# A change to a kernel

A Trainium2 kernel in raw Bass. Each change is traced through the code before it is run; then its result is given, and at the end why.

## The inputs

From the reference program:

~~~python
D_MODEL = 2048
BATCH = 1
SEQ = 256
DEPTH = 1
MOBA_HEADS = 8
MOBA_HEAD_DIM = 128
MOBA_WIDTH = MOBA_HEADS * MOBA_HEAD_DIM
MOBA_BLOCK = 256
MOBA_TOPK = 3
MOBA_Q_CHUNK = 64
PARTIAL_ROPE_DIM = MOBA_HEAD_DIM // 4
MLA_HEADS = 8
MLA_NOPE_DIM = 128
MLA_ROPE_DIM = 64
MLA_V_DIM = 128
MLA_Q_RANK = 512
MLA_KV_RANK = 256
MLA_WIDTH = MLA_HEADS * MLA_V_DIM
MLA_Q_BLOCK = 128
ROPE_THETA = 500000.0
D_FF = -(-8 * D_MODEL // (3 * 256)) * 256
EPS = 1e-6
N_BRANCHES = 2
IN_SIZES = (MOBA_WIDTH, MOBA_WIDTH, MOBA_WIDTH, MLA_Q_RANK, MLA_KV_RANK, MLA_ROPE_DIM, N_BRANCHES * D_MODEL)
IN_COLS = sum(IN_SIZES)
GLA_HEADS = 4
GLA_DK = 128
GLA_DV = 256
GLA_RANK = 16
GLA_TAU = 16.0
GLA_CHUNK = 64
DIFF_HEADS = 4
DIFF_DQK = 128
DIFF_DV = 2 * DIFF_DQK
Q_BLOCK = 128
D_FF_2 = 5632
CONV_W = 3
GLA_QK = GLA_HEADS * GLA_DK
GLA_V = GLA_HEADS * GLA_DV
DIFF_QK = DIFF_HEADS * 2 * DIFF_DQK
DIFF_V = DIFF_HEADS * DIFF_DV
MIX_WIDTH = GLA_V + DIFF_V
IN_COLS_2 = sum(IN_SPLITS)
def setup_inputs(seed=0):
    out = dict(first_inputs(seed))
    for name, value in second_inputs(seed + 1).items():
        if name != "x":
            out[name + "_2"] = value
    return out
def setup_inputs(seed=0):
    import zlib
    import numpy as np
    out = dict(_drawn_inputs(seed))
    spreads = {}
    factors = {'attn_norm': 5.311,
     'q_norm': 8.0,
     'kv_norm': 8.0,
     'b_alpha_2': 2.754,
     'lambda_q1_2': 8.0,
     'conv_b_2': 4.983,
     'ffn_norm': 8.0}
    for name, (base, spread) in spreads.items():
        noise = np.random.default_rng([zlib.crc32(name.encode()), seed]).standard_normal(out[name].shape)
        drawn = base * np.exp(spread * noise) if base else spread * noise
        out[name] = __import__('jax').numpy.asarray(drawn.astype(out[name].dtype))
    for name, factor in factors.items():
        out[name] = (out[name] * factor).astype(out[name].dtype)
    return out
~~~

## The kernel

This version passes the check below. Parts that the changes do not touch are left out, as marked.

~~~python
from contextlib import ExitStack
import numpy as np
import concourse.bass as bass
from concourse import mybir
F32 = mybir.dt.float32
F32R = mybir.dt.float32r
I32 = mybir.dt.int32
U16 = mybir.dt.uint16
ALU = mybir.AluOpType
ACT = mybir.ActivationFunctionType
AX = mybir.AxisListType
ds = bass.ds
# ... lines 13 to 16 left out
CK = 2
# ... lines 18 to 23 left out
KD = D // P
DT = D // W
DFF = 5632
KF = DFF // P
# ... lines 28 to 61 left out
S_K = dict(out=(0, 3, 5), ffn=(0, 2, 4), ffn2=(0, 3, 5))
# ... lines 63 to 65 left out
D_RUNS = (D_S, D_S2)
E_AGAIN = (7, 11)
E_FORMS = tuple(sorted(D_S2[:4] + E_AGAIN))
PLACES = ((1, 0, 3, 5, 2, 4), (0, 1, 2, 4, 3, 5))
F_FIRST = 1
O_S = (3, 5)
E_S = ()
FD, FE, FF_, FG = 0, 1, 2, 3
class Pair:
    def __init__(self, no, run, stage, i, nk, forms, c0, g0, t0):
        self.no, self.run, self.stage, self.i, self.nk, self.forms = no, run, stage, i, nk, forms
# ... lines 77 to 80 left out
    def set(self, k):
        return self.g0 + self.forms.index(k)
# ... lines 83 to 137 left out
def two_blocks(nc, a, out):
    ctx = ExitStack()
    with ctx:
# ... lines 141 to 276 left out
        f_hi, f_lo, f_used = sem("f_hi"), sem("f_lo"), sem("f_used")
        t1_ok, t2_ok, t3_ok, t4_ok = sem("t1_ok"), sem("t2_ok"), sem("t3_ok"), sem("t4_ok")
        t_hi, t_lo, t_used = sem("t_hi"), sem("t_lo"), sem("t_used")
# ... lines 280 to 384 left out
        for run, stages_of in enumerate((("out", "ffn", "down"), ("ffn2", "down2"))):
            tile0 = PH[stages_of[0]][1]
            for stage in stages_of:
                first = F_FIRST if stage == "ffn2" else 0
                for i in range(first, dict(out=DT // 2, ffn=FT, ffn2=FT, down=DT // 2, down2=DT // 2)[stage]):
                    nk, forms = KD // CK, S_K.get(stage)
                    if stage in ("down", "down2"):
                        nk, forms = KF // CK, E_FORMS if stage == "down2" and i else D_RUNS[run]
                    elif i == first:
                        forms = dict(out=O_S, ffn=E_S, ffn2=S_K["ffn2"][1:])[stage]
                    p = Pair(sum(map(len, runs)), run, stage, i, nk, forms, c, g, tile0)
                    runs[run].append(p)
                    c, g = c + 2 * p.nk, g + len(p.forms)
# ... lines 398 to 402 left out
        ffn_b = run_b[3:-2]
# ... lines 404 to 426 left out
        def t_set(p, k):
            if p.wide:
                return tf[:, p.set(k) % 2], tf_raw[:, p.set(k) % 2]
# ... lines 430 to 450 left out
        def _(sp):
# ... lines 452 to 508 left out
            def beside_chunk(p, k, h):
                if p in ffn_b and (k, h) == (7, 0):
                    turn_plane(p.i - 1, 0, 0)
                if p in ffn_b and (k, h) == (7, 1):
                    turn_plane(p.i - 1, 0, 1)
                    turn_plane(p.i - 1, 1, 0)
                if (p in ffn_b[1:] or p is d0) and (k, h) == (0, 1):
# ... lines 516 to 562 left out
        def _(pe):
# ... lines 564 to 634 left out
            def plain(phase, k, x, n_pairs, sides=None, item=None):
                n0, t0, _, per = PH[phase]
# ... lines 637 to 644 left out
            def couple(phase, k, xs, n_pairs, hooks, sides=None, k0=(0, 0)):
                n0, t0, _, per = PH[phase]
# ... lines 647 to 737 left out
            for _ in range(WARM):
# ... lines 739 to 742 left out
            for _ in range(WARM // 2):
                nc.tensor.transpose(misf[1][:, 0:P], ident[:, :], ident[:, :])
            x_item(1)
            n0, t0, _, per = PH["qkv"]
# ... lines 747 to 779 left out
            n0, t0, _, per = PH["gate0"]
# ... lines 781 to 785 left out
            n0, t0, _, per = PH["ckv"]
            tile(Count(n0), 0, KD, xa, tiles_of(t0), t0 % 2, width=W_CKV,
                 hook={4: lambda: turn(i0, stg, 0)})
            n0, t0, _, per = PH["uq"]
# ... lines 790 to 795 left out
            n0, t0, _, per = PH["ukv"]
# ... lines 797 to 811 left out
            n0, t0, _, per = PH["gate1"]
# ... lines 813 to 821 left out
            n0, t0, _, per = PH["branch"]
# ... lines 823 to 871 left out
            def forms(p, k):
# ... lines 873 to 878 left out
            def strassen(p, k, begun):
                ca, cb, g = p.chunk(k, 0), p.chunk(k, 1), p.set(k)
                end = k == p.forms[-1]
# ... lines 882 to 888 left out
                form = forms(p, k)
# ... lines 890 to 930 left out
            for p in run_b:
                begun = set()
                for k in range(p.nk):
# ... lines 934 to 952 left out
                    if k in p.forms:
# ... lines 954 to 957 left out
            n0, t0, _, per = PH["in2a"]
# ... lines 959 to 977 left out
            n0, t0, _, per = PH["in2b"]
# ... lines 979 to 1056 left out
            n0, t0, _, per = PH["o2"]
# ... lines 1058 to 1083 left out
            n0, t0, _, per = PH["ffn2"]
# ... lines 1085 to 1088 left out
            for p in run_c:
                begun = set()
                for k in range(p.nk):
# ... lines 1092 to 1105 left out
                    if k in p.forms:
# ... lines 1107 to 1122 left out
        def _(act):
# ... lines 1124 to 1166 left out
            n0, t0, _, per = PH["qkv"]
# ... lines 1168 to 1243 left out
            n0, t0, _, per = PH["gate0"]
# ... lines 1245 to 1293 left out
            n0, t0, _, per = PH["gate1"]
# ... lines 1295 to 1337 left out
            def f_hi_of(p, k, h):
# ... lines 1339 to 1342 left out
                if k in p.forms and h == 1:
                    act.wait_ge(t3_ok, p.set(k) + 1)
                nc.scalar.activation(wf[:, f_slot[c], 0, :, :], wf_raw[:, f_slot[c], 1, :, :], ACT.Copy)\
                    .then_inc(f_hi, 1)
            def t_hi_of(p, k):
                tt, tr = t_set(p, k)
                act.wait_ge(t4_ok, p.set(k) + 1)
# ... lines 1350 to 1376 left out
            def p1_copy(p):
                act.wait_ge(t_used, p.set(p.forms[-1]) + 1)
# ... lines 1379 to 1384 left out
                elif p in ffn_b:
# ... lines 1386 to 1391 left out
            def first_chunks(p):
                f_hi_of(p, 0, 0)
                f_hi_of(p, 0, 1)
                if 0 in p.forms:
# ... lines 1396 to 1468 left out
            for p in ffn_b:
# ... lines 1470 to 1494 left out
            for p in (d0, d1):
                for k in range(2, p.nk):
# ... lines 1497 to 1499 left out
                    if p is d0 and k == 2:
                        gates_on(ffn_b[-1])
# ... lines 1502 to 1509 left out
                    if k in p.forms:
# ... lines 1511 to 1516 left out
            n0, t0, _, per = PH["in2a"]
# ... lines 1518 to 1709 left out
            for p in run_c[:n_ffn]:
# ... lines 1711 to 1735 left out
                if 0 in after.forms:
# ... lines 1737 to 1741 left out
            for k in range(2, e0.nk):
# ... lines 1743 to 1753 left out
                if k in e0.forms:
# ... lines 1755 to 1772 left out
            for k in range(2, e1.nk):
# ... lines 1774 to 1782 left out
                if k in e1.forms:
# ... lines 1784 to 1796 left out
        def _(dve):
# ... lines 1798 to 1872 left out
            n0, t0, _, per = PH["qkv"]
# ... lines 1874 to 1959 left out
            n0, t0, _, per = PH["gate0"]
# ... lines 1961 to 2017 left out
            n0, t0, _, per = PH["gate1"]
# ... lines 2019 to 2079 left out
            def sums(p, k):
                ca, cb, g = p.chunk(k, 0), p.chunk(k, 1), p.set(k)
                sa, sb, tr = f_slot[ca], f_slot[cb], t_set(p, k)[1]
                dve.wait_ge(f_in[sa], 16 * f_turn[ca])
                dve.wait_ge(f_in[sb], 16 * f_turn[cb])
                if not p.wide:
                    dve.wait_ge(t_used, g)
                elif g >= 2:
                    dve.wait_ge(t_used, g - 1)
                b11, b21 = (wf_raw[:, sa, 1, kk, :] for kk in range(2))
                b12, b22 = (wf_raw[:, sb, 1, kk, :] for kk in range(2))
                f1, f2, f4 = (tr[:, 1, f, :] for f in range(3))
                V.tensor_tensor(f1, b11, b12, ALU.add).then_inc(t1_ok, 1)
                V.tensor_tensor(b12, b12, b22, ALU.add).then_inc(t3_ok, 1)
                yield
                dve.wait_ge(t1_ok, g + 1)
                V.tensor_tensor(f2, f1, b22, ALU.add).then_inc(t2_ok, 1)
                dve.wait_ge(t2_ok, g + 1)
                V.tensor_tensor(f4, f2, b21, ALU.add).then_inc(t4_ok, 1)
                yield
            def f_lo_of(p, k, h):
                c = p.chunk(k, h)
                dve.wait_ge(f_hi, c + 1)
                V.tensor_tensor(wf[:, f_slot[c], 1, :, :], wf_raw[:, f_slot[c], 1, :, :],
                                wf[:, f_slot[c], 0, :, :].bitcast(F32), ALU.subtract).then_inc(f_lo, 1)
            def t_lo_of(p, k):
                tt, tr = t_set(p, k)
                dve.wait_ge(t_hi, p.set(k) + 1)
                V.tensor_tensor(tt[:, 1, :, :], tr[:, 1, :, :], tt[:, 0, :, :].bitcast(F32), ALU.subtract)\
                    .then_inc(t_lo, 1)
            def strassen(p, k):
                for _ in sums(p, k):
                    pass
                dve.wait_ge(t4_ok, p.set(k) + 1)
                f_lo_of(p, k, 0)
                f_lo_of(p, k, 1)
                t_lo_of(p, k)
            def middle(p):
                du, us = sums_of(p)
                dve.wait_ge(p1_out, p.no + 1)
                V.tensor_tensor(us[:, 0, :], misf[1][:, W:2 * W], du[:, 0, :], ALU.subtract).then_inc(v_ok, 1)
                dve.wait_ge(v_ok, p.no + 1)
                V.tensor_tensor(du[:, 1, :], misf[0][:, W:2 * W], us[:, 0, :], ALU.add).then_inc(x_ok, 1)
                V.tensor_tensor(us[:, 0, :], misf[1][:, 0:W], us[:, 0, :], ALU.add).then_inc(u_ok, 1)
            def middle_end(p):
                du, us = sums_of(p)
                dve.wait_ge(x_ok, p.no + 1)
                V.tensor_tensor(us[:, 1, :], misf[1][:, 0:W], du[:, 1, :], ALU.add).then_inc(y_ok, 1)
            def finish(p):
                du = sums_of(p)[0]
                out = stg if p is e0 else du
                dve.wait_ge(f_used, p.chunk(p.nk - 1, 0) + 1)
                if not p.forms:
                    for t in range(TT):
                        V.tensor_copy(du[:, t, :], acc[p.par][:, t, :]).then_inc(tile_sum, 1)
                    return
                dve.wait_ge(y_ok, p.no + 1)
                V.tensor_tensor(out[:, 0, :], acc[p.par][:, 0, :], du[:, 0, :], ALU.add).then_inc(tile_sum, 1)
                V.tensor_tensor(out[:, 1, :], acc[p.par][:, 1, :], du[:, 1, :], ALU.subtract).then_inc(tile_sum, 1)
            def finish_up(p):
                us = sums_of(p)[1]
                out = stg2 if p is e0 else us
                dve.wait_ge(f_used, p.chunk(p.nk - 1, 1) + 1)
                if not p.forms:
                    for t in range(TT):
                        V.tensor_copy(us[:, t, :], acc[1 - p.par][:, t, :]).then_inc(tile_sum, 1)
                    return
                for t in range(TT):
                    V.tensor_tensor(out[:, t, :], acc[1 - p.par][:, t, :], us[:, t, :], ALU.add).then_inc(tile_sum, 1)
            def gated_up(p):
                dve.wait_ge(gate_ok, p.i + 1)
                if p.i:
                    dve.wait_ge(planes_ok, 2 * p.i)
                dve.wait_ge(tile_sum, 4 * (p.no + 1))
                for t in range(TT):
                    V.scalar_tensor_tensor(stg[:, t, :], usum[:, t, :], rs_h[:, t:t + 1], dsum[:, t, :],
                                           ALU.mult, ALU.mult).then_inc(staged, 1)
            def new_strip(p, h):
                x, j = sums_of(p)[h], 2 * p.i + h
                dve.wait_ge(tile_sum, 4 * p.no + 2 * h + 2)
                for t in range(TT):
                    V.tensor_tensor(hres[:, t, j * W:(j + 1) * W], hres[:, t, j * W:(j + 1) * W], x[:, t, :], ALU.add)\
                        .then_inc(staged, 1)
            def ff_forms(m, run=0):
                for q, k in enumerate(D_RUNS[run]):
                    if k // 2 == m:
                        dve.wait_ge(ff_out, FT * run + m + 1)
                        a11, a21 = (ff_raw[:, 2 * k, t * P:(t + 1) * P] for t in range(2))
                        a12, a22 = (ff_raw[:, 2 * k + 1, t * P:(t + 1) * P] for t in range(2))
                        d = a21
                        e, f, g = (ef_raw[:, q, 1, j, :] for j in range(3))
                        if run:
                            d, e, f, g = (ef4_raw[:, q, 1, j, :] for j in range(4))
                        chain.step(V.tensor_tensor(e, a21, a22, ALU.subtract))
                        chain.step(V.tensor_tensor(d, a21, a11, ALU.subtract))
                        chain.step(V.tensor_tensor(f, a22, d, ALU.subtract))
                        V.tensor_tensor(g, a12, f, ALU.subtract).then_inc(ef_sum, 1)
            def ff_split_lo(m, run=0):
                dve.wait_ge(hi_side, (i2, PH["ffn2"][2])[run] + m + 1)
                V.tensor_tensor(ff_lo[:, 4 * m:4 * m + 4, :], ff_raw[:, 4 * m:4 * m + 4, :],
                                ff_hi[:, 4 * m:4 * m + 4, :].bitcast(F32), ALU.subtract).then_inc(side, 1)
                for q, k in enumerate(D_RUNS[run]):
                    if k // 2 == m:
                        dve.wait_ge(ef_hi, len(D_S) * run + q + 1)
                        dst, src = (ef4, ef4_raw) if run else (ef, ef_raw)
                        V.tensor_tensor(dst[:, q, 1, :, :], src[:, q, 1, :, :], dst[:, q, 0, :, :].bitcast(F32),
                                        ALU.subtract).then_inc(ef_lo, 1)
            def x2_lo(j, pair):
                side_lo(i3 + j, xb, 4 * j, [gfin[:, 4 * j + q:4 * j + q + 1] for q in range(4)], pair=pair)
            i3 = PH["down"][2]
            def h_lo(j):
# ... lines 2191 to 2208 stand in the diff
            results(Count(F_OLD), -1)
            mix(Count(odd + 2 * (DT - 1)), D + (DT - 1) * W, lambda: f_lo_of(out0, 0, 1))
            x_form_lo("out", 0)
            f_lo_of(out0, 1, 0)
            f_lo_of(out0, 1, 1)
            x_form_lo("out", 1)
            f_lo_of(out0, 2, 0)
            f_lo_of(out0, 2, 1)
            side_lo(i1 - 1, xa, 4 * (DT - 1))
            strassen(out0, 3)
            x_forms("out", 2)
            f_lo_of(out0, 4, 0)
            f_lo_of(out0, 4, 1)
            x_form_lo("out", 2)
            strassen(out0, 5)
            f_lo_of(out0, 6, 0)
            f_lo_of(out0, 6, 1)
            f_lo_of(out0, 7, 0)
            f_lo_of(out0, 7, 1)
            middle(out0)
            to_next(out0)
            f_lo_of(out1, 1, 1)
            f_lo_of(out1, 2, 0)
            dve.wait_ge(res_in, 16)
            new_strip(out0, 0)
            f_lo_of(out1, 2, 1)
            strassen(out1, 3)
            new_strip(out0, 1)
            f_lo_of(out1, 4, 0)
            f_lo_of(out1, 4, 1)
            strassen(out1, 5)
            for k in (6, 7):
                f_lo_of(out1, k, 0)
                f_lo_of(out1, k, 1)
            middle(out1)
            middle_end(out1)
            f_lo_of(f0, 0, 0)
            h_lo(0)
            finish(out1)
            f_lo_of(f0, 0, 1)
            finish_up(out1)
            f_lo_of(f0, 1, 0)
            h_lo(1)
            new_strip(out1, 0)
            f_lo_of(f0, 1, 1)
            new_strip(out1, 1)
            f_lo_of(f0, 2, 0)
            f_lo_of(f0, 2, 1)
            h_lo(2)
            f_lo_of(f0, 3, 0)
            h_lo(3)
            dve.wait_ge(side, i1 + 1)
            x_forms("ffn", 0)
            f_lo_of(f0, 3, 1)
            f_lo_of(f0, 4, 0)
            x_form_lo("ffn", 0)
            f_lo_of(f0, 4, 1)
            dve.wait_ge(side, i1 + 2)
            x_forms("ffn", 1)
            f_lo_of(f0, 5, 0)
            x_form_lo("ffn", 1)
            f_lo_of(f0, 5, 1)
            norm4(2, ss_h4, ss_h, rs_h, SQ["h"])
            f_lo_of(f0, 6, 0)
            dve.wait_ge(side, i1 + 3)
            x_forms("ffn", 2)
            f_lo_of(f0, 6, 1)
            x_form_lo("ffn", 2)
            f_lo_of(f0, 7, 0)
            f_lo_of(f0, 7, 1)
            for done in (p1_out, v_ok, x_ok, y_ok):
                V.engine_nop().then_inc(done, 1)
            to_next(f0)
            for p in ffn_b:
                f_lo_of(p, 1, 1)
                strassen(p, 2)
                gated_up(run_b[p.no - 1])
                f_lo_of(p, 3, 0)
                f_lo_of(p, 3, 1)
                strassen(p, 4)
# ... lines 2289 to 2292 left out
                middle_end(p)
# ... lines 2294 to 2307 left out
            for p in (d0, d1):
                for k in range(1, p.nk):
                    if k == 1:
                        f_lo_of(p, 1, 1)
                        if p is d0:
                            gated_up(ffn_b[-1])
                        else:
                            new_strip(d0, 1)
                    elif k in p.forms:
# ... lines 2317 to 2324 left out
                middle_end(p)
# ... lines 2326 to 2332 left out
            n0, t0, _, per = PH["in2a"]
# ... lines 2334 to 2609 left out
            for p in run_c[:n_ffn]:
# ... lines 2611 to 2628 left out
                if after.wide:
                    more = sums(after, 0)
                    next(more)
                    middle_end(p)
                    next(more)
                    dve.wait_ge(t4_ok, after.set(0) + 1)
# ... lines 2635 to 2640 left out
                else:
                    middle_end(p)
# ... lines 2643 to 2650 left out
            for k in range(1, e0.nk):
                if k == 1:
                    f_lo_of(e0, 1, 1)
                elif k in e0.forms:
# ... lines 2655 to 2671 left out
            middle_end(e0)
# ... lines 2673 to 2700 left out
            for k in range(1, e1.nk):
                if k == 1:
                    f_lo_of(e1, 1, 1)
                elif k in e1.forms:
# ... lines 2705 to 2708 left out
                if k + 4 == E_AGAIN[0]:
                    forms_again(E_AGAIN[0], e0.set(D_S2[AGAIN_PLACE]) + 1)
                if k + 3 == E_AGAIN[0]:
                    forms_again_lo(1)
                if k + 2 == E_AGAIN[1]:
                    forms_again(E_AGAIN[1], e1.set(E_AGAIN[0]) + 1)
# ... lines 2715 to 2718 left out
                if k == e1_sum:
                    middle(e1)
                    middle_end(e1)
# ... lines 2722 to 2764 left out
        def _(pool):
# ... lines 2766 to 2848 left out
            pool.wait_ge(t_used, e1.set(D_S2[1]) + 1)
# ... lines 2850 to 2867 left out
~~~

## The check

Each version is built for the chip and then run in the instruction-level simulator with its race detector on. The run must end, and the outputs must be finite and agree with the reference within bounds. A version can fail by a data race, a semaphore race, a deadlock, NaN or inf, wrong values, a read of memory that it has not written, or a refusal by the build. The simulator fills memory that was never written with NaN and refuses most reads of bytes that still belong to an earlier tile. The race detector takes semaphore waits and drains, with what follows from them, as order. Queue order serves between TensorE's matmuls and transposes, except in the row-tile case below; on another engine it does not order a compute instruction's write after an earlier compute instruction's read, whatever the distance. It also counts as data races, when nothing orders them, two engines on one PSUM bank and 32-partition quadrant, reads included; two matmuls from different row tiles of one tiling mode into one bank and quadrant; and two Pool instructions in which different Q7 cores both read or both write the same 16 partitions, the cores being counted from each operand's start partition. A wait on an engine's compute instruction covers its earlier compute instructions. Most reads of SBUF or PSUM bytes last written under another tensor's name are refused, padding included.

## Change 1, to the kernel above

~~~diff
--- before.py
+++ after.py
@@ -2191,18 +2191,24 @@
                 side_lo(i1 + j, xb, 4 * j, gains(V_FFN + 4 * j), pair=j % 2)
             def to_next(p):
                 after = run_b[p.no + 1]
-                more = sums(after, 0)
-                next(more)
-                if p.forms and p not in ffn_b:
-                    middle_end(p)
-                next(more)
-                dve.wait_ge(t4_ok, after.set(0) + 1)
-                f_lo_of(after, 0, 0)
+                if p not in ffn_b:
+                    more = sums(after, 0)
+                    next(more)
+                    if p.forms:
+                        middle_end(p)
+                    next(more)
+                    dve.wait_ge(t4_ok, after.set(0) + 1)
+                    f_lo_of(after, 0, 0)
+                else:
+                    for _ in sums(after, 0):
+                        pass
+                    dve.wait_ge(t4_ok, after.set(0) + 1)
+                    f_lo_of(after, 0, 0)
                 f_lo_of(after, 0, 1)
                 t_lo_of(after, 0)
-                f_lo_of(after, 1, 0)
                 finish(p)
                 finish_up(p)
+                f_lo_of(after, 1, 0)
             x_forms("out", 0)
             f_lo_of(out0, 0, 0)
             x_forms("out", 1)
~~~

### Trace

1. The diff is one hunk, inside `to_next(p)` on the VectorE queue.
   - The body splits on `p not in ffn_b`. Touched: the `sums(after, 0)` generator (`wf_raw`, the `tf` set, t1_ok to t4_ok) and `middle_end` (`us`, y_ok).
   - For `p in ffn_b`, `sums` is drained by a `for` loop.
   - `f_lo_of(after, 1, 0)` moves from before `finish(p)` to after `finish_up(p)`. Touched: `wf`, f_hi, f_lo, and indirectly `acc`, `du`, `us`, f_used, tile_sum.

2. First branch, p not in ffn_b. `run_b` begins out0, out1, f0, and `ffn_b = run_b[3:-2]` leaves d0 and d1 at the end. The printed callers outside `ffn_b` are `to_next(out0)` and `to_next(f0)`.
   - out0 has `O_S = (3, 5)`, so `if p.forms` is true and `middle_end(out0)` comes between the two `next` calls, as before.
   - f0 has `E_S = ()`, so it is skipped, as before. The old test `p.forms and p not in ffn_b` gives the same value in each case.

3. Second branch, p in ffn_b. Did the old code issue anything between the two yields? `p not in ffn_b` was false there, so no.
   - The `for` loop resumes `sums` once more after the second yield, but nothing follows that yield. The instructions are the same five waits and four adds, in the same order.
   - The wait on `t4_ok` at `after.set(0) + 1` stands on both paths before the in-place `f_lo_of(after, 0, 0)`. The streams are identical up to `t_lo_of`.

4. The split therefore changes nothing; only the move matters. New tail: f_lo(after,0,0), f_lo(after,0,1), t_lo(after,0), finish(p), finish_up(p), f_lo(after,1,0).

5. Semaphore count of f_lo. It has one increment per chunk, and consumers would count by c. With after's first chunk at c0, the old order was c0, c0+1, c0+2, then c0+3 from the next caller.
   - `finish` and `finish_up` increment tile_sum only.
   - After `to_next(out0)` comes `f_lo_of(out1, 1, 1)`. After `to_next(f0)` the loop opens with `f_lo_of(p, 1, 1)` for `ffn_b[0]`. A middle pair does the same, and d0 opens with `f_lo_of(p, 1, 1)` at k == 1.
   - The sequence c0, c0+1, c0+2, c0+3 holds at every seam.
   - tile_sum still gets two increments from `finish` and two from `finish_up`, four per pair, in the same order.

6. Can this deadlock? `finish(p)` waits `f_used >= p.chunk(7, 0) + 1`, and `finish_up` waits `p.chunk(7, 1) + 1`. For out0 with c0 = 0, those are 15 and 16. Does TensorE need f_lo of `after.chunk(1, 0)`, number 18 there, before it completes chunk 15?
   - TensorE runs `for p in run_b: ... for k in range(p.nk)`, so chunks of `after` come after p's.
   - By the time `finish` is reached, all of p's own low parts are issued: out0's `f_lo_of(out0, 7, 1)` precedes `middle(out0)`. f0's `f_lo_of(f0, 7, 1)` precedes its call too.
   - Next, can ScalarE hold up TensorE while waiting on the moved f_lo? `f_hi_of` waits t3_ok for a Strassen chunk, already given by `sums`. Chunk (after,1,0) has h = 0, so it has no t3_ok wait.
   - The weight loads reuse slots after f_used, which TensorE gives for earlier chunks.
   - The moved instruction also waited on f_hi. Delaying that wait removes a hold in front of `finish`, so tile_sum can only be reached with fewer prerequisites.
   - Some TensorE lines in the pair loop are left out, but nothing printed makes p's last chunk depend on after's chunk (1,0). No cycle appears.

7. Did the old `dve.wait_ge(f_hi, after.chunk(1, 0) + 1)` order something that `finish` needs? It covered ScalarE's earlier instructions. `finish` touches `acc` and `du`, and `finish_up` touches `acc` and `us`.
   - For a pair with forms, du[:, 0] was put there by `p1_copy`, and `middle` waits `p1_out >= p.no + 1` before using it. The gate reads of the previous pair's `dsum` are met by `gated_up`, which waits `gate_ok` inside p's loop, before `finish(p)`.
   - For f0 the copies overwrite `du` and `us`, read earlier by `new_strip(out1, 0)` and `new_strip(out1, 1)` on VectorE. Queue order does not serve for that write after a read. The later h_lo calls and `dve.wait_ge(side, i1 + 3)`, with `norm4`, come after those strips have produced `hres`, and the sides are made from it. That order rests on waits before `to_next(f0)`, not on the moved f_hi wait. The f_hi waits for (after,0,0) and (after,0,1) also remain in front of `finish`.

8. VectorE hazards inside `finish`. `finish` waits `y_ok >= p.no + 1`, which covers `middle_end`'s read of du[:, 1] and the earlier u_ok write of us[:, 0]. `finish_up` follows the same wait. The moved instruction supplied none of these. For f0, the engine_nops keep the y_ok count, and its `not p.forms` path does not wait on y_ok.

9. PSUM. `finish` reads `acc[p.par]` after the f_used of p's last h = 0 chunk, and `finish_up` reads `acc[1 - p.par]` after that of h = 1. These are the same waits as before. Could TensorE enter those banks for `after` earlier than the reads? It would be let in by tile_sum, given by the reads themselves; the wait lines are left out but the increments are attached to the same instructions. The Trainium skill's PSUM page demands that different engines be kept apart per bank and quadrant, and the move alters neither side of that gate.

10. The moved subtract itself. It reads `wf_raw[:, slot, 1]` and `wf[:, slot, 0]`, then writes `wf[:, slot, 1]`. Its f_hi wait travels with it inside `f_lo_of`. TensorE cannot consume or release the slot until f_lo reaches c0+3, so no load can refill it meanwhile. Could another engine have used tile_sum as proof that this subtract was done? Gates and strips wait on tile_sum to read `du` and `us`, not the slot, and the slot's own users come through f_lo and f_used.

11. Operands, shapes and space are unchanged, so there is no build or rounding effect. The riskiest new access is the earlier `finish` read of `acc` and its write of `du`. It is closed by the f_used waits, y_ok on pairs with forms, and `gated_up`'s gate_ok wait. The forecast is a pass with only timing moved; what doubt remains sits in the left-out TensorE and ScalarE waits.

Verdict before the run: it passes the check (chance of passing: 91 in 100).

### Result

The version passed the check. It also gave the right result on a Trainium2 chip.

## Why change 1 passed

A near version failed with a data race:

~~~text
RaceCondition: Single-core race (core 0)
READ(wf_raw_73) without proper synchronization with prior op WRITE(wf_72) which is DVE instruction #600, but this READ is only synchronized with DVE instructions through #595.
Prior Instruction I-18799 : DVE TensorTensor wait:S[f_hi]>=65 out=[dt.float32r@wf_72_set+5120:[[12288, 128], [1, 1024]]] in=[dt.float32@wf_raw_73_set+5120:[[12288, 128], [1, 1024]], dt.float32@wf_72_set+4096:[[12288, 128], [1, 1024]]] op=AluOpType.subtract  update:S[f_lo]++1
[cut]
~~~

From that version to this one:

~~~diff
--- before.py
+++ after.py
@@ -2201,8 +2201,8 @@
                     f_lo_of(after, 0, 0)
                 else:
-                    f_lo_of(after, 0, 0)
                     for _ in sums(after, 0):
                         pass
                     dve.wait_ge(t4_ok, after.set(0) + 1)
+                    f_lo_of(after, 0, 0)
                 f_lo_of(after, 0, 1)
                 t_lo_of(after, 0)
~~~

The place that could most easily break is the rewritten `else` branch. `f_lo_of(after, 0, 0)` writes `wf[:, f_slot[c], 1, :, :]`, while `sums(after, 0)` reads b11 and b21 from `wf_raw[:, sa, 1, kk, :]` of the same chunk. The message gives the subtract the same offset, 5120, for its `wf` output and its `wf_raw` input, so it works in place. The sums must read first.

This version runs the adds, then `dve.wait_ge(t4_ok, after.set(0) + 1)`, then the subtract. The f4 add, last of the four, raises t4_ok, and by the check's rule a wait on a compute instruction covers its engine's earlier compute instructions.

The near version put `f_lo_of(after, 0, 0)` before the loop. Its message names a TensorTensor that waits `f_hi>=65`, writes `wf_72` and is DVE instruction #600. The later read of `wf_raw_73` is ordered only through #595. The reader is likely the f1 add, since the message does not print it. With 16 chunks per pair counted from 0, chunk 64 is chunk (0, 0) of the second pair of `ffn_b`.

The rule comes from the check and the message. The Trainium skill's VectorE page adds that the DRAIN does not make a same-engine read-after-write safe. A wait after the early subtract would still leave the adds reading low parts (not run).

The moved `f_lo_of(after, 1, 0)` carries its f_hi wait and keeps its place in the f_lo sequence.

The trace in hindsight. The forecast was right. Step 3 decided it: it found the same adds before "the in-place `f_lo_of(after, 0, 0)`" and the t4_ok wait between them. Recounted for out0 from 0: waits 15 and 16, and the moved chunk 18, agree. Step 11 ranks the earlier `finish` as riskiest, while the near version broke at the order that step 3 had closed. Steps 6, 7, 9 and 10 lean on left-out lines: the TensorE waits, the body of `p1_copy`, `sums_of`, and the users of f_lo and tile_sum. The passing check settles the doubts about deadlock and simulated races; the chip run shows a right result there, not the absence of every hazard.

To carry over. When a change reorders in-place splits and sums of the same raw chunk on VectorE, check that every add reading the raw bytes is issued first and that a wait that covers the last add, or an explicit drain, stands before the split overwrites them.
